# A change to a kernel

A Trainium2 kernel in Tile for eight cores. Each change is traced through the code before it is run; then its result is given, and at the end why.

## The inputs

From the reference program:

~~~python
D_MODEL = 1024
BATCH = 1
SEQ = 256
DEPTH = 2
DEC_BATCH = 1
DEC_SEQ = 1024
PAST_LEN = 512
GRID_W = 64
D_MIX = 2 * D_MODEL
A_INNER = D_MIX // 2
A_HEAD_DIM = 64
A_HEADS = A_INNER // A_HEAD_DIM
A_GROUPS = 4
A_HPG = A_HEADS // A_GROUPS
A_D_STATE = 128
A_GN = A_GROUPS * A_D_STATE
A_CONV = 4
A_CONV_CH = A_INNER + 2 * A_GN
A_CHUNK = 128
A_IN = A_INNER + A_CONV_CH + 2 * A_HEADS
B_CH = D_MIX // 2
B_CONV = 31
B_IN = 3 * B_CH
L0_IN = A_IN + B_IN
L0_OUT = A_INNER + B_CH
C_WIDTH = D_MIX
C_GROUPS = 16
C_GROUP_DIM = C_WIDTH // C_GROUPS
C_CHUNK = 128
L1_IN = 3 * C_WIDTH
ALPHA = (2 * DEPTH) ** 0.25
BETA = (8 * DEPTH) ** -0.25
LN_EPS = 1e-5
RMS_EPS = 1e-5
POS_BASE = 10000.0
kernel_name = "hybrid_ssd_conformer_gmlp_diffusion_step"
_first_inputs = setup_float32
_narrow_inputs = setup_float32
~~~

The reference program's inputs, by name, type and shape, before any split over the cores:

~~~text
x_prompt: bfloat16 [1, 256, 1024]
x_sample: bfloat16 [1, 1024, 1024]
state_ssd_fwd_l0: bfloat16 [1, 16, 64, 128]
state_ssd_bwd_l0: bfloat16 [1, 16, 64, 128]
c: bfloat16 [1, 1024]
c_ctx: bfloat16 [1024]
ada_w_l0: bfloat16 [1024, 3072]
ada_b_l0: bfloat16 [3072]
w_in_l0: bfloat16 [1024, 6176]
a_conv_w_l0: bfloat16 [4, 2048]
a_conv_b_l0: bfloat16 [2048]
a_dt_bias_f_l0: bfloat16 [16]
a_dt_bias_b_l0: bfloat16 [16]
a_log_f_l0: bfloat16 [16]
a_log_b_l0: bfloat16 [16]
a_d_l0: bfloat16 [16]
a_norm_w_l0: bfloat16 [1024]
b_conv_w_l0: bfloat16 [31, 1024]
b_conv_b_l0: bfloat16 [1024]
b_ln_g_l0: bfloat16 [1024]
b_ln_b_l0: bfloat16 [1024]
w_out_l0: bfloat16 [2048, 1024]
ln_g_l0: bfloat16 [1024]
ln_b_l0: bfloat16 [1024]
ada_w_l1: bfloat16 [1024, 3072]
ada_b_l1: bfloat16 [3072]
w_in_l1: bfloat16 [1024, 6144]
c_ln_g_l1: bfloat16 [2048]
c_ln_b_l1: bfloat16 [2048]
c_ws_l1: bfloat16 [16, 128, 128]
c_bs_l1: bfloat16 [16, 128]
w_out_l1: bfloat16 [2048, 1024]
ln_g_l1: bfloat16 [1024]
ln_b_l1: bfloat16 [1024]
~~~

## The kernel

This version passes the check below. Parts that the changes do not touch are left out, as marked.

~~~python
import numpy as np
# ... lines 2 to 7 stand in the diff
OP = mybir.AluOpType
RG = [list(range(8))]
ALPHA = 4.0 ** 0.25
EPS = 1e-5
CORES = ("core_a", "core_b", "hbm")
def input_shard_spec():
    return {
        "ada_w_l0": (None, CORES),
        "ada_w_l1": (None, CORES),
        "ada_b_l0": (CORES,),
        "ada_b_l1": (CORES,),
        "state_ssd_fwd_l0": (None, CORES, None, None),
        "state_ssd_bwd_l0": (None, CORES, None, None),
        "a_dt_bias_f_l0": (CORES,),
# ... lines 22 to 28 left out
def _bf(a):
    import jax.numpy as jnp
    return np.asarray(jnp.asarray(a, dtype=jnp.float32).astype(jnp.bfloat16))
def _consts():
# ... lines 33 to 35 left out
    le = (i[:, None] <= i[None, :])
    ge = (i[:, None] >= i[None, :])
    eye = (i[:, None] == i[None, :])
    masks = np.concatenate([gt, lt, le, ge, eye], axis=1).astype(np.float32)
# ... lines 40 to 50 left out
def kernel(tc, ins, outs):
    nc = tc.nc
    ins = {k: v[:] for k, v in ins.items()}
    outs = [o[:] for o in outs]
    pid = nc.partition_id()
# ... lines 56 to 58 left out
    def after(inst, *prev, sync=True):
        cls = mybir.DependencyClass.Sync if sync else mybir.DependencyClass.NoSync
        for p in prev:
            if p is not None:
                tc.add_manual_dep(inst.ins, p.ins.name, mybir.DependencyInfo(cls, mybir.DependencyReason.DATA), reason="order")
    def W(name, cols, w):
        return ins[name].rearrange("(k p) n -> p k n", p=128)[:, :, cols:cols + w]
    from contextlib import ExitStack
    es = ExitStack()
    with es:
        cp = es.enter_context(tc.sbuf_pool(name="const", bufs=1))
        pp = es.enter_context(tc.psum_pool(name="ps", bufs=1))
        sp = es.enter_context(tc.sbuf_pool(name="small", bufs=2))
        t1 = es.enter_context(tc.sbuf_pool(name="tok", bufs=1))
        wop = es.enter_context(tc.sbuf_pool(name="wo", bufs=1, side="right"))
        def ps(tag="mm", shape=(128, 512), dt=F32, bufs=3):
            return pp.tile(list(shape), dt, name=tag, tag=tag, bufs=bufs)
# ... lines 76 to 82 left out
        adab = [cp.tile([1, 384], BF, name=f"adab{l}") for l in range(2)]
        crow = cp.tile([16, 128], BF, name="crow")
        masks = cp.tile([128, 5, 128], BF, name="masks")
        M_GT, M_LT, M_LE, M_GE, EYE = (masks[:, m, :] for m in range(5))
        pos = ap.tile([80, 2048], BF, name="pos")
        w0 = xp.tile([128, 8, 900], BF, name="w0")
        wsrc = ins["w_in_l0"].rearrange("(k p) n -> p k n", p=128)
        bcol = pid // 2
        offs = [3104 + pid * 128, 4128 + pid * 128, 5152 + pid * 128, 1024 + pid * 128,
                2048 + bcol * 128, 2560 + bcol * 128, pid * 128]
        def load_w0(m, eng):
            eng.dma_start(out=w0[:, :, 128 * m:128 * m + 128], in_=wsrc[:, :, bass.ds(offs[m], 128)])
        xpr = ins["x_prompt"].rearrange("o (c p) n -> p (o c) n", p=128)
        xsa = ins["x_sample"].rearrange("o (c p) n -> p (o c) n", p=128)
        xtg = [ap.tile([128, n, 1024], BF, name=f"xtok{i}") for i, n in enumerate((2, 4, 4))]
        q_ = nc.sync
        q_.dma_start(out=adaw[0][:], in_=ins["ada_w_l0"].rearrange("(k p) n -> p k n", p=128))
        nc.scalar.dma_start(out=crow[0:8, :], in_=ins["c_ctx"].rearrange("(k p) -> k p", p=128))
        nc.scalar.dma_start(out=crow[8:16, :], in_=ins["c"].rearrange("o (k p) -> (o k) p", p=128))
        nc.scalar.dma_start(out=masks[:], in_=masks_d[:, :].rearrange("p (m f) -> p m f", m=5))
        nc.scalar.dma_start(out=adab[0][:], in_=ins["ada_b_l0"].rearrange("(o n) -> o n", o=1))
        q_.dma_start(out=xtg[0][:], in_=xpr)
        load_w0(3, q_)
        ones = cp.tile([128, 128], BF, name="ones")
        nc.vector.memset(ones[:], 1.0)
        vr = cp.tile([128, 128], BF, name="vr")
        nc.vector.memset(vr[:], 0.0)
        wbr = cp.tile([32, 128], BF, name="wbr")
        nc.vector.memset(wbr[:], 0.0)
        hrow = cp.tile([1, 10], BF, name="hrow")
        brow = cp.tile([1, 256], BF, name="brow")
        st_in = l0.tile([128, 2, 128], BF, name="st_in")
        cofs = [pid * 128, 1024 + bcol * 128, 1536 + bcol * 128]
        small = []
        for j, nm in enumerate(("a_dt_bias_f_l0", "a_dt_bias_b_l0", "a_log_f_l0", "a_log_b_l0", "a_d_l0")):
            small.append((hrow[:, 2 * j:2 * j + 2], ins[nm].rearrange("(o n) -> o n", o=1)))
        for j in range(3):
            small.append((vr[32 + 4 * j:36 + 4 * j, :], ins["a_conv_w_l0"][:, bass.ds(cofs[j], 128)]))
            small.append((vr[44 + j:45 + j, :], ins["a_conv_b_l0"][bass.ds(cofs[j], 128)].rearrange("(o n) -> o n", o=1)))
        for j in range(2):
            small.append((brow[:, 128 * j:128 * j + 128], ins["a_conv_b_l0"][bass.ds(cofs[j], 128)].rearrange("(o n) -> o n", o=1)))
        small.append((vr[47:48, :], ins["b_conv_b_l0"].rearrange("(o n) -> o n", o=1)))
        for j, nm in enumerate(("b_ln_g_l0", "b_ln_b_l0", "a_norm_w_l0", "ln_g_l0", "ln_b_l0", "ln_g_l1", "ln_b_l1")):
            small.append((vr[48 + 8 * j:56 + 8 * j, :], ins[nm].rearrange("(k p) -> k p", p=128)))
        small.append((vr[104:120, :], ins["c_ln_g_l1"].rearrange("(k p) -> k p", p=128)))
        for k4 in range(8):
            nj = 4 if k4 < 7 else 3
            small.append((wbr[4 * k4:4 * k4 + 4, 0:32 * nj].rearrange("q (j c) -> q j c", c=32),
                          ins["b_conv_w_l0"][4 * k4:4 * k4 + nj, :].rearrange("j (q c) -> q j c", c=32)))
# ... lines 132 to 160 left out
        o1024 = cp.tile([128, 128], BF, name="o1024")
# ... lines 162 to 164 left out
        zrow = cp.tile([1, 512], BF, name="zrow")
# ... lines 166 to 172 left out
        def adaln(l):
            pa = ps("pcs", (128, 6), bufs=2)
# ... lines 175 to 181 left out
            with tc.collective(replica_groups=RG, stream="s0", shared_outs=[al[:]], sems=1) as cc:
                inc = cc.remote_dma_broadcast_einops(al[:], mine[:], remote_sem=cc.sems[0], repeat="R p f -> S p R f")
                cc.wait_inc(cc.sems[0], inc, acquire=[al[:]])
# ... lines 185 to 191 left out
        def evac(out, in_):
            nev[0] += 1
            if nev[0] % 2:
                return nc.vector.tensor_copy(out, in_)
            return nc.scalar.activation(out, in_, ACT.Copy)
        sh0, sc0, ga0 = ada0
        TB = ((0, 256), (256, 512), (768, 512))
        def xT(gi):
# ... lines 200 to 210 left out
            for k in range(8):
                p = ps()
                nc.tensor.matmul(p[:], pos[:, 128 * k:128 * k + 128], pos[:, 1024 + t0 - 256:1024 + t0 + 256], start=True, stop=True, skip_group_check=True)
                for q in range(n // 128):
                    nc.tensor.matmul(p[:, 128 * q:128 * q + 128], xtg[gi][:, q, 128 * k:128 * k + 128], EYE,
                                     start=False, stop=True, skip_group_check=True)
                if k % 2:
                    nc.vector.tensor_scalar(hT[:, k, t0:t0 + n], p[:], sc0[:, k, 1:2], sh0[:, k, 1:2], OP.mult, OP.add)
                else:
                    nc.scalar.activation(hT[:, k, t0:t0 + n], p[:], ACT.Identity, scale=sc0[:, k, 1:2], bias=sh0[:, k, 1:2])
        xT(0)
        pv = ps("pcs", (128, 160), BF, bufs=2)
        nc.tensor.transpose(pv[:, 0:128], vr[:], EYE)
        nc.tensor.transpose(pv[:, 128:160], wbr[:], EYE[0:32, 0:32])
        vc = cp.tile([128, 160], F32, name="vc")
        nc.vector.tensor_copy(vc[:], pv[:])
        ph = ps("pcs", (128, 10), bufs=2)
        nc.tensor.matmul(ph[:], ones[0:1, :], hrow[:], start=True, stop=True)
        hb = cp.tile([128, 10], F32, name="hb")
        nc.vector.tensor_copy(hb[:], ph[:])
        dga = xp.tile([128, 12, 128], BF, name="dga")
        for k in range(12):
            nc.gpsimd.tensor_scalar(dga[:, k, :], EYE, vc[:, 32 + k:33 + k], None, OP.mult)
        dI = l0.tile([128, 2, 128], BF, name="dI")
        for h in range(2):
            nc.gpsimd.tensor_scalar(dI[:, h, :], EYE, hb[:, 8 + h:9 + h], None, OP.mult)
        q32 = cp.tile([128, 32], BF, name="q32")
        with nc.allow_low_precision("0/1"):
            nc.vector.tensor_reduce(q32[:], EYE.rearrange("p (b t) -> p t b", b=4), mybir.AxisListType.X, OP.add)
        dgb = xp.tile([128, 8, 4, 32], BF, name="dgb")
        wbh = cp.tile([128, 32], BF, name="wbh")
        nc.vector.tensor_scalar(wbh[:], vc[:, 128:160], 0.5, None, OP.mult)
        nc.gpsimd.tensor_tensor(dgb[:].rearrange("p k q c -> p (k q) c"), wbh[:].unsqueeze(2).broadcast_to([128, 32, 32]),
                                q32[:].unsqueeze(1).broadcast_to([128, 32, 32]), OP.mult)
        x0a = t1.tile([128, 8, 160], BF, name="xa", tag="xa", bufs=1)
        def own_tokens():
            for k0 in (0, 4):
                p = ps(shape=(128, 4, 128))
                for k in range(4):
                    cs = slice(128 * (k0 + k), 128 * (k0 + k) + 128)
                    nc.tensor.matmul(p[:, k, :], xo_s[:, cs], EYE, start=True, stop=False)
                    nc.tensor.matmul(p[:, k, :], pos[:, cs], sel_o[:], start=False, stop=True)
                nc.scalar.activation(x0a[:, k0:k0 + 4, 32:160], p[:], ACT.Copy, scale=ALPHA)
            p = ps(shape=(128, 8, 32))
            for k in range(8):
                nc.tensor.matmul(p[:, k, :], xo_p[:, 128 * k:128 * k + 128], EYE[0:32, 0:32], start=True, stop=True)
            nc.scalar.activation(x0a[:, :, 0:32], p[:], ACT.Copy, scale=ALPHA)
        def proj(m, t0, n):
            p = ps()
# ... lines 260 to 272 left out
        pdt = ps("pcs", (128, 10, 4), bufs=2)
# ... lines 274 to 281 left out
        def in_proj(t0, n):
            for j in range(3):
                p = proj(3 + j, t0, n)
                evac(raw[j][:, RO(t0):RO(t0) + n], p[:, 0:n])
            for c in range(t0 // 128, (t0 + n) // 128):
                for k in range(8):
                    nc.tensor.matmul(pdt[:, c, :], hT[:, k, 128 * c:128 * c + 128], w0[:, k, 896:900], start=(k == 0), stop=False)
                nc.tensor.matmul(pdt[:, c, :], ones[0:1, :], hrow[:, 0:4], start=False, stop=True)
        def conv4(t0, n):
            for j in (1, 2):
                p = ps()
# ... lines 293 to 295 left out
                last_silu.append(nc.scalar.activation(bcT[j - 1][:, t0:t0 + n], p[:, 0:n], ACT.Silu, bias=vc[:, 44 + j:45 + j]))
            for cp2 in range(t0 // 256, (t0 + n) // 256):
                p = ps(shape=(128, 2, 256))
                for q in range(2):
                    c = 2 * cp2 + q
                    o = RO(128 * c)
                    for j in range(2):
                        for k in range(4):
                            nc.tensor.matmul(p[:, q, 128 * j:128 * j + 128], raw[j][:, o + k - 2:o + k + 126], dga[:, 4 * j + k, :], start=(k == 0), stop=False)
                        nc.tensor.matmul(p[:, q, 128 * j:128 * j + 128], ones[0:1, :], brow[:, 128 * j:128 * j + 128], start=False, stop=True)
                last_silu.append(nc.scalar.activation(xsB[:, 2 * cp2:2 * cp2 + 2, :], p[:], ACT.Silu))
# ... lines 307 to 315 left out
        after(spl, *last_silu, sync=False)
        aneg = l0.tile([128, 4], F32, name="aneg")
        ae = nc.scalar.activation(aneg[:], hb[:, 4:8], ACT.Exp)
        after(ae, spl, sync=False)
        dta = l0.tile([128, 10, 4], F32, name="dta")
        nc.vector.scalar_tensor_tensor(dta[:], dt[:], -1.0, aneg[:].unsqueeze(1).broadcast_to([128, 10, 4]), OP.mult, OP.mult)
        own_tokens()
        ada1 = adaln(1)
        ada = [ada0, ada1]
        esa.close()
        wo0 = wop.tile([128, 16, 1024], BF, name="wo", tag="wo", bufs=1)
        so0 = ins["w_out_l0"].rearrange("(k p) n -> p k n", p=128)
        so1 = ins["w_out_l1"].rearrange("(k p) n -> p k n", p=128)
        s1 = ins["w_in_l1"].rearrange("(k p) n -> p k n", p=128)
        for q in range(4):
            nc.sync.dma_start(out=wo0[:, 4 * q:4 * q + 4, :], in_=so0[:, 4 * q:4 * q + 4, :])
        for k in range(8):
# ... lines 333 to 338 stand in the diff
        nc.gpsimd.memset(upad[:, 0:16], 0.0)
        nc.gpsimd.memset(upad[:, 272:288], 0.0)
        nc.gpsimd.memset(upad[:, 1312:1332], 0.0)
        gsrc = l0.tile([128, 8, 160], BF, name="gsrc")
        usrc = l0.tile([128, 8, 160], BF, name="usrc")
        uall = l0.tile([128, 8, 160], BF, name="uall")
        gall = l0.tile([128, 8, 160], BF, name="gall")
        sz = l0.tile([128, 1280], BF, name="sz")
        def tanh_of(p, n):
            th = sp.tile([128, 512], BF, name="th")
            after(nc.scalar.activation(th[:, 0:n], p[:, 0:n], ACT.Tanh, scale=0.5), spl, sync=False)
            return th
        def zp(i):
# ... lines 352 to 354 left out
            nc.vector.scalar_tensor_tensor(sz[:, t0:t0 + n], th[:, 0:n], 1.0, p[:, 0:n], OP.add, OP.mult)
        def glu(i):
# ... lines 357 to 359 left out
            nc.vector.scalar_tensor_tensor(upad[:, UO(t0):UO(t0) + n], th[:, 0:n], 1.0, p[:, 0:n], OP.add, OP.mult)
# ... lines 361 to 364 left out
        def conv31(i):
            t0, n = TB[i]
            p = ps()
# ... lines 368 to 371 left out
            nc.scalar.activation(a2a_view(usrc, t0, n), tokv(p[:, 0:n], t0, n), ACT.Identity, bias=vc[:, 47:48])
        def gatep(i):
# ... lines 374 to 376 left out
            nc.vector.scalar_tensor_tensor(a2a_view(gsrc, t0, n), tokv(th[:, 0:n], t0, n), 1.0, tokv(p[:, 0:n], t0, n), OP.add, OP.mult)
        def a2a_u():
            with tc.collective(replica_groups=RG, stream="u", shared_outs=[uall[:], gall[:]], sems=2) as cc:
                for k, (d, s) in enumerate(((uall, usrc), (gall, gsrc))):
                    inc = cc.remote_dma_broadcast_einops(d[:], s[:], remote_sem=cc.sems[k], rearrange="R p S f -> S p R f")
                    cc.wait_inc(cc.sems[k], inc, acquire=[d[:]])
# ... lines 383 to 385 left out
        pst = ps("pcs", (128, 2, 128), BF, bufs=2)
        for d in range(2):
            nc.tensor.transpose(pst[:, d, :], st_in[:, d, :], EYE)
        H, Hb = [None, None], [None, None]
        seen = set()
        def unit(d, c):
            e_col = 127 if d == 0 else 0
            cs = slice(128 * c, 128 * c + 128)
            first, last = {0: (0, 1), 1: (1, 0)}[d], {0: (1, 9), 1: (0, 2)}[d]
            if c == (0, 1)[d]:
                H[d] = Hb[d] = None
            if c == (2, 9)[d]:
                H[d] = S_.tile([128, 128], F32, name="H", tag=f"H{d}")
                nc.vector.tensor_copy(H[d][:], pst[:, d, :])
                Hb[d] = S_.tile([128, 128], BF, name="Hb", tag=f"Hb{d}")
                nc.vector.tensor_copy(Hb[d][:], pst[:, d, :])
            rh = S_.tile([128, 2, 128], BF, name="rh", tag="rh")
            nc.gpsimd.tensor_tensor(rh[:], masks[:, 2 + d, :].unsqueeze(1).broadcast_to([128, 2, 128]),
                                    dta[:, c, 2 * d:2 * d + 2].unsqueeze(2).broadcast_to([128, 2, 128]), OP.mult)
            p = ps("le", (128, 2, 2, 128), bufs=2)
            nc.tensor.matmul(p[:, 0], M_GT if d == 0 else M_LT, rh[:], start=True, stop=True)
            nc.tensor.matmul(p[:, 1], ones[:], rh[:], start=True, stop=True)
            LE = S_.tile([128, 2, 2, 128], BF, name="LE", tag="LE")
            nc.scalar.activation(LE[:], p[:], ACT.Exp)
            pcs = ps("pcs", (128, 2, 128), bufs=2)
            nc.tensor.matmul(pcs[:, 0, :], BT[:, cs], CT[:, cs], start=True, stop=True)
            cbm = S_.tile([128, 128], BF, name="cbm", tag="cbm")
            nc.vector.tensor_tensor(cbm[:], pcs[:, 0, :], masks[:, 2 + d, :], OP.mult)
            M = S_.tile([128, 2, 128], BF, name="M", tag="M")
            nc.vector.tensor_tensor(M[:], LE[:, 0], cbm[:].unsqueeze(1).broadcast_to([128, 2, 128]), OP.mult)
            ce = S_.tile([128, 2, 128], BF, name="ce", tag="ce")
            nc.vector.tensor_tensor(ce[:], LE[:, 1], CT[:, cs].unsqueeze(1).broadcast_to([128, 2, 128]), OP.mult)
            xs_c = xsB[:, c, 0:128].rearrange("p (h f) -> p h f", h=2)
            xd = S_.tile([128, 2, 64], BF, name="xd", tag="xd")
            nc.gpsimd.tensor_tensor(xd[:], xs_c, dt[:, c, 2 * d:2 * d + 2].unsqueeze(2).broadcast_to([128, 2, 64]), OP.mult)
            need_state = not (c == last[1])
            if need_state:
                xdd = S_.tile([128, 2, 64], BF, name="xdd", tag="xdd")
                nc.vector.tensor_tensor(xdd[:], xd[:], LE[:, 0, :, e_col].unsqueeze(2).broadcast_to([128, 2, 64]), OP.mult)
                nc.tensor.matmul(pcs[:, 1, :], xsB[:, c, 128:256], xdd[:].rearrange("p h f -> p (h f)"), start=True, stop=True)
            py = ps("py", (128, 128), bufs=1)
            second = c in seen
            seen.add(c)
            if second:
                nc.tensor.matmul(py[:], EYE, ypart[:, c, :], start=True, stop=True, skip_group_check=True)
            for h in range(2):
                o = py[64 * h:64 * h + 64, :]
                mm = [(xd[:, h, :], M[:, h, :])]
                if d == 0:
                    mm.append((xsB[:, c, 64 * h:64 * h + 64], dI[:, h, :]))
                if Hb[d] is not None:
                    mm.append((Hb[d][:, 64 * h:64 * h + 64], ce[:, h, :]))
                for n_, (a, b) in enumerate(mm):
                    nc.tensor.matmul(o, a, b, start=(n_ == 0 and not second), stop=(n_ == len(mm) - 1), skip_group_check=second)
            if second:
                nc.vector.tensor_tensor(a2a_view(ysrc, 128 * c, 128), tokv(py[:], 128 * c, 128), tokv(sz[:, cs], 128 * c, 128), OP.mult)
            else:
                nc.scalar.activation(ypart[:, c, :], py[:], ACT.Copy)
            if need_state:
                Hn = S_.tile([128, 128], F32, name="H", tag=f"H{d}")
                if H[d] is None:
                    nc.vector.tensor_copy(Hn[:], pcs[:, 1, :])
                else:
                    for h in range(2):
                        hs = slice(64 * h, 64 * h + 64)
                        nc.vector.scalar_tensor_tensor(Hn[:, hs], H[d][:, hs], LE[:, 1, h, e_col:e_col + 1], pcs[:, 1, hs], OP.mult, OP.add)
                if c == last[0]:
                    nc.gpsimd.tensor_copy(hfin[:, d, :], Hn[:])
                else:
                    Hb[d] = S_.tile([128, 128], BF, name="Hb", tag=f"Hb{d}")
                    nc.vector.tensor_copy(Hb[d][:], Hn[:])
                H[d] = Hn
        zp(0)
        for (d, c) in ((0, 0), (1, 1)):
            unit(d, c)
        glu(0)
        glu(1)
        for (d, c) in ((0, 1), (1, 0)):
            unit(d, c)
        glu(2)
        shifts()
        pf = ps("pcs", (128, 2, 128), BF, bufs=2)
        for d in range(2):
# ... lines 469 to 475 stand in the diff
            for fn, i in filler[2 * s_:2 * s_ + 2]:
# ... lines 477 to 482 stand in the diff
            inc = cc.remote_dma_broadcast_einops(yall[:], ysrc[:], remote_sem=cc.sems[0], rearrange="R p S f -> S p R f")
# ... lines 484 to 510 stand in the diff
            nc.vector.tensor_scalar(y[:].bitcast(I32), v.bitcast(I32), -0.5, float(0x5f3759df), OP.mult, OP.add)
            for it in range(3):
                nc.vector.tensor_tensor(a[:], v, y[:], OP.mult)
                nc.vector.scalar_tensor_tensor(a[:], a[:], -0.5, y[:], OP.mult, OP.mult)
                if it < 2:
                    y2 = pool.tile(shp, F32, name="nwy", tag="nwy", bufs=2)
                    nc.vector.scalar_tensor_tensor(y2[:], a[:], 1.5, y[:], OP.add, OP.mult)
# ... lines 518 to 546 stand in the diff
        nc.vector.tensor_scalar(hq[:], vc[:, 48:64], 0.25, None, OP.mult)
        uth = t0p.tile([128, 8, 160], BF, name="uth")
        for b in range(8):
            nc.scalar.activation(uth[:, b, :], ub[:, b, :], ACT.Tanh, scale=hg[:, b:b + 1], bias=hg[:, 8 + b:9 + b])
            nc.vector.tensor_scalar(ub[:, b, :], ub[:, b, :], hq[:, b:b + 1], hq[:, 8 + b:9 + b], OP.mult, OP.add)
# ... lines 552 to 558 stand in the diff
            p = ps("le", (128, 2, 160), bufs=2)
            for q in range(2):
# ... lines 561 to 598 stand in the diff
        sh1, sc1, ga1 = ada[1]
        lng, lnb = vc[:, 72:80], vc[:, 80:88]
        mg = t1.tile([128, 8, 2], F32, name="mg")
        mb = t1.tile([128, 8, 2], F32, name="mb")
        nc.gpsimd.tensor_tensor(mg[:], sc1[:], lng.unsqueeze(2).broadcast_to([128, 8, 2]), OP.mult)
        nc.gpsimd.tensor_tensor(mb[:], sc1[:], lnb.unsqueeze(2).broadcast_to([128, 8, 2]), OP.mult)
# ... lines 605 to 642 stand in the diff
                nc.tensor.matmul(pvp[32 * b:32 * b + 32, :], h1[:, k, 0:32], w1[1][:, k, 512 * b:512 * b + 512], start=(k == 0), stop=(k == 7),
                                 tile_position=(0, 32 * b))
        bst = l1.tile([128, 6], F32, name="bst")
        nc.vector.bn_stats(bst[:], pvp[:])
        mvp = l1.tile([128, 2], F32, name="mvp")
        nc.vector.bn_aggr(mvp[:], bst[:])
        mm2 = l1.tile([128, 2], F32, name="mm2")
        nc.vector.tensor_copy(mm2[:, 0:1], mvp[:, 0:1])
        nc.vector.scalar_tensor_tensor(mm2[:, 1:2], mvp[:, 0:1], mvp[:, 0:1], mvp[:, 1:2], OP.mult, OP.add)
        qs = l1.tile([128, 4, 32], F32, name="qs")
        nc.vector.tensor_scalar(qs[:], q32[:].unsqueeze(1).broadcast_to([128, 4, 32]), 0.25, None, OP.mult)
        pq = ps("pcs", (128, 2), bufs=2)
        nc.tensor.matmul(pq[:], qs[:].rearrange("p b t -> p (b t)"), mm2[:], start=True, stop=True)
        mq = l1.tile([128, 2], F32, name="mq")
        nc.vector.tensor_copy(mq[:], pq[:])
        vq = l1.tile([128, 2], F32, name="vq")
        nc.vector.tensor_tensor(vq[:, 0:1], mq[:, 0:1], mq[:, 0:1], OP.mult)
        nc.vector.tensor_tensor(vq[:, 0:1], mq[:, 1:2], vq[:, 0:1], OP.subtract)
        nc.vector.tensor_scalar(vq[:, 0:1], vq[:, 0:1], 0.0, EPS, OP.max, OP.add)
        rsqrt(vq[:, 1:2], vq[:, 0:1], l1, True)
        vhp = l1.tile([128, 512], BF, name="vhp")
        nc.vector.tensor_scalar(vhp[:], pvp[:], mq[:, 0:1], vq[:, 1:2], OP.subtract, OP.mult)
        vdram = nc.dram_tensor("vprompt", [8 * 128 * 512], BF)
        vd = vdram[:]
        vmine = nc.dram_tensor("vmine", [128 * 512], BF)
        nc.sync.dma_start(out=vmine[:].rearrange("(p f) -> p f", p=128), in_=vhp[:])
# ... lines 669 to 684 stand in the diff
            pvs.append(p)
        mvs = l1.tile([128, 2], F32, name="mvs")
        nc.vector.bn_aggr(mvs[:], bs4[:].rearrange("p b s -> p (b s)"))
        rs_ = l1.tile([128, 2], F32, name="rs_")
        nc.vector.tensor_scalar(rs_[:, 1:2], mvs[:, 1:2], EPS, None, OP.add)
        rsqrt(rs_[:, 0:1], rs_[:, 1:2], l1, True)
        nc.vector.scalar_tensor_tensor(rs_[:, 1:2], mvs[:, 0:1], -1.0, rs_[:, 0:1], OP.mult, OP.mult)
        for b in range(4):
            if b % 2:
                nc.vector.tensor_scalar(vh[:, 512 * b:512 * b + 512], pvs[b][:], mvs[:, 0:1], rs_[:, 0:1], OP.subtract, OP.mult)
            else:
                nc.scalar.activation(vh[:, 512 * b:512 * b + 512], pvs[b][:], ACT.Identity, scale=rs_[:, 0:1], bias=rs_[:, 1:2])
        ug = l1.tile([128, 16, 160], BF, name="ug")
        trip = [(0, 3), (3, 3), (6, 3), (9, 3), (12, 3), (15, 1)]
        for (b0, nb) in trip:
            pg = ps("mm", (128, 3, 160))
            for b in range(nb):
                for k in range(8):
                    nc.tensor.matmul(pg[:, b, :], w1[2][:, k, 128 * (b0 + b):128 * (b0 + b) + 128], h1[:, k, :], start=(k == 0), stop=(k == 7))
            sg = sp.tile([128, 3, 160], BF, name="sg")
            nc.scalar.activation(sg[:, 0:nb, :], pg[:, 0:nb, :], ACT.Silu)
            pu = ps("mm", (128, 3, 160))
            for b in range(nb):
                for k in range(8):
                    nc.tensor.matmul(pu[:, b, :], w1[0][:, k, 128 * (b0 + b):128 * (b0 + b) + 128], h1[:, k, :], start=(k == 0), stop=(k == 7))
            nc.vector.tensor_tensor(ug[:, b0:b0 + nb, :], pu[:, 0:nb, :], sg[:, 0:nb, :], OP.mult)
        ss = l1.tile([128, 16, 160], BF, name="ss")
        for (b0, nb) in trip:
            p = ps("le", (128, 3, 160), bufs=2)
            for b in range(nb):
                gi = b0 + b
                nc.tensor.matmul(p[:, b, 32:160], vh[:, 128 * gi:128 * gi + 128], wT[:, gi, :], start=True, stop=True)
# ... lines 717 to 740 stand in the diff
~~~

## The check

Each version is built for the chip and then run in the instruction-level simulator with its race detector on. The run must end, and the outputs must be finite and agree with the reference within bounds. A version can fail by a data race, a semaphore race, a deadlock, NaN or inf, wrong values, a read of memory that it has not written, or a refusal by the build. The simulator fills memory that was never written with NaN and refuses most reads of bytes that still belong to an earlier tile. Tile gives a tile its slot at its first write; tiles of one tag take their slots in the order in which the code first writes them, while other ready work may be reordered; a deadlock over slots is found when the kernel is built.

## Change 1, to the kernel above

~~~diff
--- before.py
+++ after.py
@@ -2,6 +2,8 @@
 from concourse import mybir
 import concourse.bass as bass
 import concourse.tile as tile
+from concourse.libnrt import PhysicalAddress, logical_to_physical_core_id
+from concourse.replica_groups import get_dma_mask_from_physical
 BF = mybir.dt.bfloat16
 F32 = mybir.dt.float32
 ACT = mybir.ActivationFunctionType
@@ -333,6 +335,31 @@
             nc.vector.tensor_scalar(wo0[:, k, :], wo0[:, k, :], vc[:, 64 + k:65 + k], None, OP.mult)
         esS = ExitStack()
         S_ = esS.enter_context(tc.sbuf_pool(name="ssd", bufs=3, reuse_waits="tile"))
+        ws = S_.tile([128, 16, 128], BF, name="ws", bufs=1)
+        nc.sync.dma_start(out=ws[:], in_=ins["c_ws_l1"].rearrange("g i j -> i g j"))
+        bB = S_.tile([128, 2048], BF, name="bB", bufs=1)
+        nc.sync.dma_start(out=bB[:], in_=ins["c_ln_b_l1"].rearrange("(o n) -> o n", o=1).broadcast_to([128, 2048]))
+        bs = S_.tile([16, 128], BF, name="bs", bufs=1)
+        nc.sync.dma_start(out=bs[:], in_=ins["c_bs_l1"])
+        wT = cp.tile([128, 16, 128], BF, name="wT")
+        sb_ = cp.tile([128, 16, 160], BF, name="sbias")
+        wTp = cp.tile([128, 16, 32], BF, name="wTp")
+        poff = (pid % 4) * 32
+        def spatial_weights():
+            for q in range(2):
+                p = ps("le", (128, 8, 128), BF, bufs=2)
+                for b in range(8):
+                    nc.tensor.transpose(p[:, b, :], ws[:, 8 * q + b, :], EYE)
+                evac(wT[:, 8 * q:8 * q + 8, :], p[:])
+            nc.gpsimd.tensor_copy(wTp[:], wT[:, :, bass.ds(poff, 32)])
+            for q in range(4):
+                p = ps("pcs", (128, 4, 128), bufs=2)
+                for b in range(4):
+                    gi = 4 * q + b
+                    nc.tensor.matmul(p[:, b, :], bB[:, 128 * gi:128 * gi + 128], wT[:, gi, :], start=True, stop=False)
+                    nc.tensor.matmul(p[:, b, :], EYE[0:16, gi:gi + 1].broadcast_to([16, 128]), bs[:], start=False, stop=True)
+                evac(sb_[:, 4 * q:4 * q + 4, 32:160], p[:])
+            nc.gpsimd.tensor_copy(sb_[:, :, 0:32], sb_[:, :, bass.ds(poff + 32, 32)])
         upad = xp.tile([128, 1332], BF, name="upad")
         U4 = xp.tile([128, 4, 1328], BF, name="U4")
         UO = lambda t0: 16 + t0 if t0 < 256 else 288 + t0 - 256
@@ -469,7 +496,7 @@
             nc.tensor.transpose(pf[:, d, :], hfin[:, d, :], EYE)
         hmine = l0.tile([128, 2, 128], BF, name="hmine")
         nc.scalar.activation(hmine[:], pf[:], ACT.Copy)
-        filler = [(zp, 1), (zp, 2), (gatep, 0), (gatep, 1), (gatep, 2), (conv31, 0), (conv31, 1), (conv31, 2)]
+        filler = [(gatep, 0), (gatep, 1), (gatep, 2), (zp, 1), (zp, 2), (conv31, 0), (conv31, 1), (conv31, 2)]
         for s_ in range(8):
             unit(0, 2 + s_)
             unit(1, 9 - s_)
@@ -477,6 +504,7 @@
                 fn(i)
             if s_ == 3:
                 a2a_u()
+        spatial_weights()
         yall = l0.tile([128, 8, 160], BF, name="yall")
         hall = l0.tile([128, 8, 256], BF, name="hall")
         with tc.collective(replica_groups=RG, stream="s2", shared_outs=[yall[:], hall[:]], sems=2) as cc:
@@ -484,27 +512,22 @@
             cc.wait_inc(cc.sems[0], inc, acquire=[yall[:]])
             inc = cc.remote_dma_broadcast_einops(hall[:], hmine[:].rearrange("p d n -> p (d n)"), remote_sem=cc.sems[1], repeat="R p f -> S p R f")
             cc.wait_inc(cc.sems[1], inc, acquire=[hall[:]])
-        for d in range(2):
-            nc.sync.dma_start(out=outs[2 + d].rearrange("o h p n -> (o h p) n").rearrange("(r q) n -> q r n", q=128),
-                              in_=hall[:, :, 128 * d:128 * d + 128])
         esS.close()
         esx.close()
         t0p = es0.enter_context(tc.sbuf_pool(name="t0", bufs=1, reuse_waits="tile"))
         w1p = es.enter_context(tc.sbuf_pool(name="w1v", bufs=1, side="right", reuse_waits="tile"))
         w1 = [None] * 3
-        def load_w1(b, pool):
+        def load_w1(b, pool, behind=None):
             w1[b] = pool.tile([128, 8, 2048], BF, name=f"w1_{b}", tag=f"w1_{b}", bufs=1)
             for k in range(0, 8, 2):
-                nc.sync.dma_start(out=w1[b][:, k:k + 2, :], in_=s1[:, k:k + 2, 2048 * b:2048 * b + 2048])
+                after(nc.sync.dma_start(out=w1[b][:, k:k + 2, :], in_=s1[:, k:k + 2, 2048 * b:2048 * b + 2048]), behind)
         load_w1(1, w1p)
-        def rsqrt(out, v, pool, newton):
+        def rsqrt(out, v, pool, newton=False):
             shp = list(v.shape)
             if not newton:
                 t = pool.tile(shp, F32, name="rq", tag="rq", bufs=1)
-                i = nc.scalar.activation(t[:], v, ACT.Sqrt)
-                with nc.allow_low_precision("bf16 factor"):
-                    nc.vector.reciprocal(out, t[:])
-                return i
+                nc.scalar.activation(t[:], v, ACT.Ln)
+                return nc.scalar.activation(out, t[:], ACT.Exp, scale=-0.5)
             y = pool.tile(shp, F32, name="nwy", tag="nwy", bufs=2)
             a = pool.tile(shp, F32, name="nwa", tag="nwa", bufs=1)
             I32 = mybir.dt.int32
@@ -518,29 +541,29 @@
                     y = y2
                 else:
                     nc.vector.scalar_tensor_tensor(out, a[:], 1.5, y[:], OP.add, OP.mult)
-        def stats(src, sq, pool, newton=False):
-            p = ps("le", (128, 2, 160), bufs=2)
-            for b in range(8):
-                nc.tensor.matmul(p[:, 0, :], o1024[:], src[:, b, :], start=(b == 0), stop=(b == 7))
-            for b in range(8):
-                nc.tensor.matmul(p[:, 1, :], o1024[:], sq[:, b, :], start=(b == 0), stop=(b == 7))
-            mean = pool.tile([128, 160], F32, name="mean", tag="mean", bufs=1)
-            nc.vector.tensor_copy(mean[:], p[:, 0, :])
-            m2 = pool.tile([128, 160], F32, name="m2", tag="m2", bufs=1)
-            nc.vector.tensor_tensor(m2[:], mean[:], mean[:], OP.mult)
+        def rstd_mr(p, n, pool, newton=False):
+            m2 = pool.tile([128, n], F32, name="m2", tag="m2", bufs=1)
+            nc.scalar.activation(m2[:], p[:, 0, :], ACT.Square)
             nc.vector.tensor_tensor(m2[:], p[:, 1, :], m2[:], OP.subtract)
-            rstd = pool.tile([128, 160], BF, name="rstd", tag="rstd", bufs=1)
+            rstd = pool.tile([128, n], BF, name="rstd", tag="rstd", bufs=1)
             nc.vector.tensor_scalar(m2[:], m2[:], 0.0, EPS, OP.max, OP.add)
             rsqrt(rstd[:], m2[:], pool, newton)
-            return mean, rstd
-        def bc8(t):
-            return t[:].unsqueeze(1).broadcast_to([128, 8, 160])
+            mr = pool.tile([128, n], BF, name="mr", tag="mr", bufs=1)
+            nc.vector.tensor_tensor(mr[:], p[:, 0, :], rstd[:], OP.mult)
+            return rstd, mr
+        def bc(t, nb):
+            return t[:].unsqueeze(1).broadcast_to([128, nb, t.shape[-1]])
         usq = t0p.tile([128, 8, 160], BF, name="sq", tag="sq")
         nc.gpsimd.tensor_tensor(usq[:], uall[:], uall[:], OP.mult)
-        mean, rstd = stats(uall, usq, t0p, newton=True)
+        pst = ps("le", (128, 2, 160), bufs=2)
+        for b in range(8):
+            nc.tensor.matmul(pst[:, 0, :], o1024[:], uall[:, b, :], start=(b == 0), stop=(b == 7))
+        for b in range(8):
+            nc.tensor.matmul(pst[:, 1, :], o1024[:], usq[:, b, :], start=(b == 0), stop=(b == 7))
+        rstd, mr = rstd_mr(pst, 160, t0p, newton=True)
         ub = t0p.tile([128, 8, 160], BF, name="ub")
-        nc.vector.tensor_tensor(ub[:], uall[:], bc8(mean), OP.subtract)
-        nc.vector.tensor_tensor(ub[:], ub[:], bc8(rstd), OP.mult)
+        nc.vector.tensor_tensor(ub[:], uall[:], bc(rstd, 8), OP.mult)
+        nc.vector.tensor_tensor(ub[:], ub[:], bc(mr, 8), OP.subtract)
         hg = t0p.tile([128, 16], F32, name="hg")
         nc.vector.tensor_scalar(hg[:], vc[:, 48:64], 0.5, None, OP.mult)
         hq = t0p.tile([128, 16], F32, name="hq")
@@ -552,7 +575,8 @@
         nc.vector.tensor_tensor(ub[:], ub[:], gall[:], OP.mult)
         nc.vector.scalar_tensor_tensor(ub[:], uth[:], 1.0, ub[:], OP.add, OP.mult)
         ysq = t0p.tile([128, 8, 160], BF, name="sq", tag="sq")
-        nc.vector.tensor_tensor(ysq[:], yall[:], yall[:], OP.mult)
+        yfirst = nc.vector.tensor_tensor(ysq[:, 0:4, :], yall[:, 0:4, :], yall[:, 0:4, :], OP.mult)
+        nc.scalar.activation(ysq[:, 4:8, :], yall[:, 4:8, :], ACT.Square)
         yr = t0p.tile([128, 4, 160], BF, name="yr")
         yv = t0p.tile([128, 4, 160], F32, name="yv")
         for gg in range(2):
@@ -561,38 +585,50 @@
                 for b in range(2):
                     nc.tensor.matmul(p[:, q, :], o256[:], ysq[:, 4 * gg + 2 * q + b, :], start=(b == 0), stop=(b == 1))
             nc.vector.tensor_scalar(yv[:, 2 * gg:2 * gg + 2, :], p[:], 4 * EPS, None, OP.add)
-        rsqrt(yr[:], yv[:], t0p, False)
+        rsqrt(yr[:], yv[:], t0p)
         yn = t0p.tile([128, 8, 160], BF, name="yn")
         nc.vector.tensor_tensor(yn[:].rearrange("p (g b) t -> p g b t", g=4), yall[:].rearrange("p (g b) t -> p g b t", g=4),
                                 yr[:].unsqueeze(2).broadcast_to([128, 4, 2, 160]), OP.mult)
-        def out_ln(wo, kin, x_res, gate, pool):
-            groups = ((0, 3), (3, 3), (6, 2))
+        def out_ln(wo, kin, x_res, gate, pool, c0, n, groups, tags, newton=False):
             accs = []
             for gi, (b0, nb) in enumerate(groups):
-                p = pp.tile([128, 3, 160], F32, name="acc", tag="mm", bufs=3)
-                nc.tensor.matmul(p[:, 0:nb, :], zrow[:, 0:128], zrow[:, 0:160 * nb], start=True, stop=True, skip_group_check=True)
+                p = pp.tile([128, nb, n], F32, name="acc", tag=tags[gi][0], bufs=tags[gi][1])
+                nc.tensor.matmul(p[:], zrow[:, 0:128], zrow[:, 0:n * nb], start=True, stop=True, skip_group_check=True)
                 accs.append((p, b0, nb))
-            for ki, (kt, kk, wk) in enumerate(kin):
-                for (p, b0, nb) in accs:
+            r = pool.tile([128, 8, n], BF, name="r", tag="r", bufs=2)
+            sq = pool.tile([128, 8, n], BF, name="sq", tag="sq", bufs=1)
+            pst = ps("le", (128, 2, n), bufs=2)
+            nc.tensor.matmul(pst[:], zrow[:, 0:128], zrow[:, 0:2 * n], start=True, stop=True, skip_group_check=True)
+            h = len(kin) // 2
+            for (p, b0, nb), ks in [(a, kin[0:h]) for a in accs] + [(a, kin[h:]) for a in accs]:
+                last = ks[-1] is kin[-1]
+                for i, (kt, kk, wk) in enumerate(ks):
                     for b in range(nb):
-                        nc.tensor.matmul(p[:, b, :], wo[:, wk, 128 * (b0 + b):128 * (b0 + b) + 128], kt[:, kk, :],
-                                         start=False, stop=(ki == len(kin) - 1), skip_group_check=True)
-            r = pool.tile([128, 8, 160], BF, name="r", tag="r", bufs=1)
-            for (p, b0, nb) in accs:
+                        nc.tensor.matmul(p[:, b, :], wo[:, wk, 128 * (b0 + b):128 * (b0 + b) + 128], kt[:, kk, c0:c0 + n],
+                                         start=False, stop=(last and i == len(ks) - 1), skip_group_check=True)
+                if not last:
+                    continue
                 for b in range(nb):
                     for (a, z, cnd) in ((0, 32, 0), (32, 160, 1)):
-                        nc.vector.scalar_tensor_tensor(r[:, b0 + b, a:z], p[:, b, a:z], gate[:, b0 + b, cnd:cnd + 1], x_res[:, b0 + b, a:z], OP.mult, OP.add)
-            sq = pool.tile([128, 8, 160], BF, name="sq", tag="sq", bufs=1)
-            nc.vector.tensor_tensor(sq[:], r[:], r[:], OP.mult)
-            mean, rstd = stats(r, sq, pool)
-            nc.vector.tensor_tensor(r[:], r[:], bc8(mean), OP.subtract)
-            nc.vector.tensor_tensor(r[:], r[:], bc8(rstd), OP.mult)
-            return r
-        xh = out_ln(wo0, [(ub, k, 8 + k) for k in range(8)] + [(yn, k, k) for k in range(8)], x0a, ga0, t1)
+                        a, z = max(a, c0), min(z, c0 + n)
+                        if a < z:
+                            nc.vector.scalar_tensor_tensor(r[:, b0 + b, a - c0:z - c0], p[:, b, a - c0:z - c0], gate[:, b0 + b, cnd:cnd + 1],
+                                                           x_res[:, b0 + b, a:z], OP.mult, OP.add)
+                nc.scalar.activation(sq[:, b0:b0 + nb, :], r[:, b0:b0 + nb, :], ACT.Square)
+                for b in range(b0, b0 + nb):
+                    nc.tensor.matmul(pst[:, 0, :], o1024[:], r[:, b, :], start=False, stop=(b == 7), skip_group_check=True)
+                for b in range(b0, b0 + nb):
+                    nc.tensor.matmul(pst[:, 1, :], o1024[:], sq[:, b, :], start=False, stop=(b == 7), skip_group_check=True)
+            return (r, *rstd_mr(pst, n, pool, newton))
+        G3 = ((0, 3), (3, 3), (6, 2))
+        xh, rstd, mr = out_ln(wo0, [(ub, k, 8 + k) for k in range(8)] + [(yn, k, k) for k in range(8)], x0a, ga0, t1, 0, 160, G3, [("mm", 3)] * 3)
         es0.close()
         w1q = es.enter_context(tc.sbuf_pool(name="w1q", bufs=1, side="right", reuse_waits="tile"))
-        load_w1(2, w1q)
-        load_w1(0, w1q)
+        load_w1(2, w1q, yfirst)
+        load_w1(0, w1q, yfirst)
+        for d in range(2):
+            nc.scalar.dma_start(out=outs[2 + d].rearrange("o h p n -> (o h p) n").rearrange("(r q) n -> q r n", q=128),
+                                in_=hall[:, :, 128 * d:128 * d + 128])
         wo1 = wop.tile([128, 16, 1024], BF, name="wo", tag="wo", bufs=1)
         for q in range(4):
             nc.sync.dma_start(out=wo1[:, 4 * q:4 * q + 4, :], in_=so1[:, 4 * q:4 * q + 4, :])
@@ -605,38 +641,18 @@
         nc.gpsimd.tensor_tensor(mb[:], mb[:], sh1, OP.add)
         h1 = t1.tile([128, 8, 160], BF, name="h1")
         x1a = t1.tile([128, 8, 160], BF, name="xa", tag="xa", bufs=1)
-        for k in range(8):
-            for (a, z, cnd) in ((0, 32, 0), (32, 160, 1)):
-                nc.vector.tensor_scalar(h1[:, k, a:z], xh[:, k, a:z], mg[:, k, cnd:cnd + 1], mb[:, k, cnd:cnd + 1], OP.mult, OP.add)
+        for k0 in range(0, 8, 2):
+            ks = slice(k0, k0 + 2)
+            nc.vector.tensor_tensor(xh[:, ks, :], xh[:, ks, :], bc(rstd, 2), OP.mult)
+            nc.vector.tensor_tensor(xh[:, ks, :], xh[:, ks, :], bc(mr, 2), OP.subtract)
+            for k in (k0, k0 + 1):
+                for (a, z, cnd) in ((0, 32, 0), (32, 160, 1)):
+                    nc.vector.tensor_scalar(h1[:, k, a:z], xh[:, k, a:z], mg[:, k, cnd:cnd + 1], mb[:, k, cnd:cnd + 1], OP.mult, OP.add)
         lnga = t1.tile([128, 16], F32, name="lnga")
         nc.gpsimd.tensor_scalar(lnga[:], vc[:, 72:88], ALPHA, None, OP.mult)
         for k in range(8):
             nc.gpsimd.tensor_scalar(x1a[:, k, :], xh[:, k, :], lnga[:, k:k + 1], lnga[:, 8 + k:9 + k], OP.mult, OP.add)
         l1 = es.enter_context(tc.sbuf_pool(name="l1", bufs=1, reuse_waits="tile"))
-        ws = l1.tile([128, 16, 128], BF, name="ws", tag="a")
-        nc.scalar.dma_start(out=ws[:], in_=ins["c_ws_l1"].rearrange("g i j -> i g j"))
-        bB = l1.tile([128, 2048], BF, name="bB", tag="b")
-        nc.scalar.dma_start(out=bB[:], in_=ins["c_ln_b_l1"].rearrange("(o n) -> o n", o=1).broadcast_to([128, 2048]))
-        bs = l1.tile([1, 2048], BF, name="bs")
-        nc.scalar.dma_start(out=bs[:], in_=ins["c_bs_l1"].rearrange("g i -> (g i)").rearrange("(o n) -> o n", o=1))
-        wT = l1.tile([128, 16, 128], BF, name="wT")
-        for q in range(2):
-            p = ps("le", (128, 8, 128), BF, bufs=2)
-            for b in range(8):
-                nc.tensor.transpose(p[:, b, :], ws[:, 8 * q + b, :], EYE)
-            evac(wT[:, 8 * q:8 * q + 8, :], p[:])
-        sb_ = l1.tile([128, 16, 160], BF, name="sbias")
-        wTp = l1.tile([128, 16, 32], BF, name="wTp")
-        poff = (pid % 4) * 32
-        nc.gpsimd.tensor_copy(wTp[:], wT[:, :, bass.ds(poff, 32)])
-        for q in range(4):
-            p = ps("pcs", (128, 4, 128), bufs=2)
-            for b in range(4):
-                gi = 4 * q + b
-                nc.tensor.matmul(p[:, b, :], bB[:, 128 * gi:128 * gi + 128], wT[:, gi, :], start=True, stop=False)
-                nc.tensor.matmul(p[:, b, :], ones[0:1, :], bs[:, 128 * gi:128 * gi + 128], start=False, stop=True)
-            evac(sb_[:, 4 * q:4 * q + 4, 32:160], p[:])
-        nc.gpsimd.tensor_copy(sb_[:, :, 0:32], sb_[:, :, bass.ds(poff + 32, 32)])
         pvp = ps("py", (128, 512), bufs=1)
         for k in range(8):
             for b in range(4):
@@ -669,16 +685,16 @@
         with tc.collective(replica_groups=RG, stream="s3", shared_outs=[vd], sems=1) as cc:
             inc = cc.remote_dma_broadcast_einops(vd, vmine[:], remote_sem=cc.sems[0], repeat="R c -> S (R c)")
             cc.wait_inc(cc.sems[0], inc, acquire=[vd])
-        vp = l1.tile([128, 4, 512], BF, name="vp", tag="b")
+        vp = l1.tile([128, 4, 512], BF, name="vp")
         vview = vd.rearrange("(c r b t f) -> c r t b f", c=2, r=4, b=4, t=32)
         cidx = pid // 4
         for q in range(4):
             nc.sync.dma_start(out=vp[32 * q:32 * q + 32, :, :], in_=vview[bass.ds(cidx, 1), q].squeeze(0) if False else vview[bass.ds(cidx, 1), q].rearrange("c t b f -> (c t) b f"))
-        vh = l1.tile([128, 2048], BF, name="vh", tag="a")
+        vh = l1.tile([128, 2048], BF, name="vh")
         pvs = []
         bs4 = l1.tile([128, 4, 6], F32, name="bs4")
         for b in range(4):
-            p = ps() if b < 3 else ps("pcs", bufs=2)
+            p = ps("le" if b < 2 else "pcs", bufs=2)
             for k in range(8):
                 nc.tensor.matmul(p[:], h1[:, k, 32:160], w1[1][:, k, 512 * b:512 * b + 512], start=(k == 0), stop=(k == 7))
             nc.vector.bn_stats(bs4[:, b, :], p[:])
@@ -717,24 +733,42 @@
                 nc.tensor.matmul(p[:, b, 0:32], vp[:, gi // 4, 128 * (gi % 4):128 * (gi % 4) + 128], wTp[:, gi, :], start=True, stop=True)
                 nc.vector.scalar_tensor_tensor(ss[:, gi, :], p[:, b, :], vc[:, 104 + gi:105 + gi], sb_[:, gi, :], OP.mult, OP.add)
             nc.vector.tensor_tensor(ug[:, b0:b0 + nb, :], ug[:, b0:b0 + nb, :], ss[:, b0:b0 + nb, :], OP.mult)
-        xf = out_ln(wo1, [(ug, k, k) for k in range(16)], x1a, ga1, t1)
-        xo = l1.tile([128, 8, 160], BF, name="xo")
-        for k in range(8):
-            nc.vector.tensor_scalar(xo[:, k, :], xf[:, k, :], vc[:, 88 + k:89 + k], vc[:, 96 + k:97 + k], OP.mult, OP.add)
-        pts = ps("le", (128, 8, 128), BF, bufs=2)
-        ptp = ps("le", (128, 8, 128), BF, bufs=2)
-        for k in range(8):
-            nc.tensor.transpose(pts[:, k, :], xo[:, k, 32:160], EYE)
-            nc.tensor.transpose(ptp[0:32, k, :], xo[:, k, 0:32], EYE)
-        fs = l1.tile([128, 1024], BF, name="fs")
-        fp = l1.tile([32, 1024], BF, name="fp")
-        nc.vector.tensor_copy(fs[:], pts[:].rearrange("p k f -> p (k f)"))
-        nc.scalar.activation(fp[:], ptp[0:32].rearrange("p k f -> p (k f)"), ACT.Copy)
-        fsa = w1p.tile([128, 8, 1024], BF, name="fsa", tag="w1_1", bufs=1)
+        fsa = w1p.tile([64, 8, 1024], BF, name="fsa", tag="w1_1", bufs=1)
         fpa = w1q.tile([32, 8, 1024], BF, name="fpa", tag="w1_2", bufs=1)
-        with tc.collective(replica_groups=RG, stream="s0", shared_outs=[fsa[:], fpa[:]], sems=2) as cc:
-            for k, (d, s) in enumerate(((fpa, fp), (fsa, fs))):
-                inc = cc.remote_dma_broadcast_einops(d[:], s[:], remote_sem=cc.sems[k], repeat="R p f -> S p R f")
-                cc.wait_inc(cc.sems[k], inc, acquire=[d[:]])
-        nc.sync.dma_start(out=outs[0].rearrange("o (r p) f -> p (o r) f", r=8), in_=fpa[:])
-        nc.scalar.dma_start(out=outs[1].rearrange("o (r p) f -> p (o r) f", r=8), in_=fsa[:])
+        def finish(c0, n, dsts, tags, stream):
+            xf, rstd, mr = out_ln(wo1, [(ug, k, k) for k in range(16)], x1a, ga1, t1, c0, n, ((0, 4), (4, 4)), tags)
+            nc.vector.tensor_tensor(xf[:], xf[:], bc(rstd, 8), OP.mult)
+            nc.vector.tensor_tensor(xf[:], xf[:], bc(mr, 8), OP.subtract)
+            for k in range(8):
+                nc.vector.tensor_scalar(xf[:, k, :], xf[:, k, :], vc[:, 88 + k:89 + k], vc[:, 96 + k:97 + k], OP.mult, OP.add)
+            srcs = []
+            for i, (d, a, z, w) in enumerate(dsts):
+                pt = ps("py" if i else "le", (128, 8, 128), BF, bufs=1 if i else 2)
+                for k in range(8):
+                    nc.tensor.transpose(pt[0:z - a, k, :], xf[:, k, a - c0:z - c0], EYE)
+                f = l1.tile([z - a, 1024], BF, name=f"f{a}")
+                if i:
+                    nc.scalar.activation(f[:], pt[0:z - a].rearrange("p k f -> p (k f)"), ACT.Copy)
+                else:
+                    nc.vector.tensor_copy(f[:], pt[0:z - a].rearrange("p k f -> p (k f)"))
+                srcs.append(f)
+            with tc.collective(replica_groups=RG, stream=stream, shared_outs=[d[:] for (d, *_) in dsts], sems=len(dsts)) as cc:
+                for arm in tc.SwitchCoreId([mybir.EngineType.Pool], n=128):
+                    rank = arm.logical % 8
+                    phys = [logical_to_physical_core_id(arm.logical - rank + r_, arm.node_id_4, trn_type="TRN2") for r_ in range(8)]
+                    tgt = PhysicalAddress.from_phys(phys[0], node_id=arm.node_id_4)
+                    masks_ = [get_dma_mask_from_physical(p_, phys[0]) for p_ in phys]
+                    mask = masks_[rank]
+                    for k, ((d, a, z, w), f) in enumerate(zip(dsts, srcs)):
+                        cc.remote_dma(d[:, rank, :], f[:], remote_sem=cc.sems[k], pid=tgt.pnc, routing_id=tgt.rid, dma_engine_mask=mask)
+                    if rank == 0:
+                        for k, (d, a, z, w) in enumerate(dsts):
+                            cc.wait_inc(cc.sems[k], sum(bin(m_).count("1") for m_ in masks_), acquire=[d[:]])
+            for k, (d, a, z, w) in enumerate(dsts):
+                nc.sync.dma_start(out=w, in_=d[:])
+        o1 = outs[1].rearrange("o (r p) f -> p (o r) f", r=8)
+        fsb = w1q.tile([64, 8, 1024], BF, name="fsb", tag="w1_0", bufs=1)
+        for t_ in (fsa, fpa, fsb):
+            nc.gpsimd.memset(t_[:].bitcast(F32), 0.0)
+        finish(0, 96, [(fpa, 0, 32, outs[0].rearrange("o (r p) f -> p (o r) f", r=8)), (fsa, 32, 96, o1[0:64])], [("mm", 3)] * 2, "f0")
+        finish(96, 64, [(fsb, 96, 160, o1[64:128])], [("mm", 3), ("pcs", 2)], "f1")
~~~

### Trace

1. The hunks in order.
 - Imports: helpers for core ids and for the DMA mask.
 - Setup: `ws`, `bB`, `bs` move to `S_` (bufs=1), and `wT`, `sb_`, `wTp` to `cp`; `spatial_weights` uses tags `le` and `pcs`; `bs` becomes [16,128].
 - `filler`: `gatep` goes before `zp`. `spatial_weights()` is called after the eight trips.
 - The DMAs that read `hall` move to the scalar queue, after `es0.close()`.
 - `load_w1` gains `behind`. `rsqrt` uses Ln and Exp.
 - `stats` becomes `rstd_mr`, giving `rstd` and `mr`; `ysq` is split over two engines.
 - `out_ln` takes a token range and tags, with `r` at bufs=2.
 - `h1` is computed after scaling by pairs. The old weight block leaves `l1`; `vp` and `vh` lose their tags; `pvs` takes `le` and `pcs`.
 - Output: `fsa`, `fpa`, `fsb`, two `finish` calls, and sends to one core.

2. Is the moved bias product the same? `EYE[0:16, gi:gi+1].broadcast_to([16, 128])` is stationary with K=16, M=128, and each column is the unit vector gi. The product is `bs[gi, n]` on every output partition. The old form multiplied ones by row gi, so the values agree. Each `p[:, b, :]` is 512 bytes and four fill one bank. Group b finishes before the next `start=True`, which by the Trainium skill's page on PSUM clears bits and not data. At gi=15 the slice `EYE[0:16, 15:16]` is within bounds.

3. Are the new tiles written before use? `ws`, `bB` and `bs` are loaded by DMA in the setup hunk. `wT` is evacuated in two halves before `wTp` reads it. `sb_[:, :, 32:160]` is filled over q=0..3 before the copy to `0:32`; with `poff` at most 96 that copy reads up to column 160. `esS.close()` follows the call, and the three surviving tiles are in `cp`.

4. Does the new filler order starve a unit of `sz`? Trip 0 runs gatep 0 and 1; trip 1 gatep 2 and zp 1; trip 2 zp 2 and conv31 0; trip 3 conv31 1 and 2, then `a2a_u()`. The first second visit is in trip 4: `unit(0, 6)`, since 6 was seen by `unit(1, 6)` in trip 3. It reads `sz` from token 768, written by zp 2 in trip 2. `unit(1, 5)` reads 640, from zp 1. Trip 7's units, c=9 and c=2, are covered too. `usrc` and `gsrc` are complete before `a2a_u`.

5. `hall` is read after `es0.close()`. Does it still hold its data? It is a tile of `l0`, whose opening line is among the lines left out; `es0` may well contain it. New pools `w1q` and `l1` then may cover its bytes. Tile's release of a tile depends on all its accessors, generated after the trace, and the read is traced. The `w1q` loads sit on the sync queue and the `hall` reads on scalar, so a load waiting for that release does not block the read on its own queue. The printed lines do not show a closed pool refusing a read, so this stays a residual risk.

6. `rsqrt` by logarithm: Ln then Exp with scale -0.5 gives v to the power -1/2. The argument is at least EPS in `rstd_mr` and 4·EPS for `yv`, so neither zero nor a negative number reaches Ln. The bf16 result is coarser than the function error.

7. `rstd_mr` has one PSUM input per VectorE instruction: `p[:, 1, :]` with `m2`, and `p[:, 0, :]` with `rstd`. The skill's limit of one PSUM tensor input holds. Algebra: x·rstd − mean·rstd equals the old result.

8. `out_ln` in PSUM. `p[:]` is cleared by a zero matmul with `start=True` over `n * nb` columns: 480 in layer 0, 384 and 256 in the finishes, all at most 512. `pst` is cleared over `2 * n`, at most 320. Later matmuls use `start=False` and accumulate, so interleaved sums in one bank do not clear each other. Layer 0 holds three `mm` banks and one `le`. Finish 1 holds one `mm`, one `pcs`, one `le`. Banks total 3+2+2+1 = 8 as before. The two halves of `kin` give each accumulator all 16 products.

9. Token ranges. For c0=0, n=96 the pairs give 0:32 and 32:96. For c0=96, n=64 the first pair becomes (96, 32) and is skipped, and the second 96:160 goes to columns 0:64. The destinations are 32 prompt rows, 64 sample rows to `o1[0:64]`, and 64 to `o1[64:128]`, which matches 160 tokens.

10. Slot order in `t1`. `r` has two slots: the first is `xh`, read until `x1a`; finish 1 takes it again as the third use, after those reads. `rstd`, `mr`, `m2` have one slot each, whose readers in finish 0 precede finish 1. No wait runs backwards.

11. `pvs` holds two `le` and two `pcs` banks until `vh` is written. Between them only `bn_stats` and small SBUF work run. The gate loop uses `mm`, and the `ss` loop takes `le` after `vh`. No cycle.

12. The final sends. `fsa`, `fpa` and `fsb` take the slots of `w1_1`, `w1_2`, `w1_0`, whose last readers are traced earlier. All three are memset before either collective, so cores other than rank 0 output zeros, not unwritten bytes. Each core writes `d[:, rank, :]` on the target, eight disjoint slices. Rank 0 waits for the sum of the eight mask bit counts, and each sender uses its own mask of that list. Could a peer's send land before rank 0's memset? The memset is an earlier write of a declared `shared_outs` tile, and a collective's ready signals are what its peers wait for. Each destination has its own semaphore. Zeros on the other cores matter only if those outputs are compared; the deliberate fill suggests one core's are taken, though no printed line says it.

13. `load_w1(2, w1q, yfirst)` waits for a VectorE instruction that depends on `yall`, not on `w1`; no cycle.

14. Weighing. No certain fault was found. The riskiest access is the send into `fsa`, closed by the ready signals of `shared_outs` and `cc.wait_inc(...)` on rank 0; next is the late read of `hall`, closed by releases that depend on all accessors. Forecast: it passes, with residual doubt on those two and on outputs of cores 1 to 7.

Verdict before the run: it passes the check (chance of passing: 62 in 100).

### Result

The version passed the check.

## Why change 1 passed

A near version deadlocked:

~~~text
concourse.bass_interp.DeadlockException: Deadlock detected!
 Core 3 deadlocked waiting for Sem108 (collective_7_88), sem=0 is_ge 128 in instruction I-7094
 Core 3 deadlocked waiting for Sem97 (barrier_Pool_Activation_PE_DVE_SP_release), sem=0 is_ge 1 in instruction I-6310
 Core 4 deadlocked wait
~~~

From that version to this one:

~~~diff
--- before.py
+++ after.py
@@ -756,14 +756,19 @@
                 for arm in tc.SwitchCoreId([mybir.EngineType.Pool], n=128):
                     rank = arm.logical % 8
-                    tgt = PhysicalAddress.from_phys(logical_to_physical_core_id(arm.logical - rank, arm.node_id_4, trn_type="TRN2"), node_id=arm.node_id_4)
-                    mask = get_dma_mask_from_physical(arm.pa.phys, tgt.phys)
+                    phys = [logical_to_physical_core_id(arm.logical - rank + r_, arm.node_id_4, trn_type="TRN2") for r_ in range(8)]
+                    tgt = PhysicalAddress.from_phys(phys[0], node_id=arm.node_id_4)
+                    masks_ = [get_dma_mask_from_physical(p_, phys[0]) for p_ in phys]
+                    mask = masks_[rank]
                     for k, ((d, a, z, w), f) in enumerate(zip(dsts, srcs)):
                         cc.remote_dma(d[:, rank, :], f[:], remote_sem=cc.sems[k], pid=tgt.pnc, routing_id=tgt.rid, dma_engine_mask=mask)
-                for k, (d, a, z, w) in enumerate(dsts):
-                    cc.wait_inc(cc.sems[k], 8 * bin(mask).count("1"), acquire=[d[:]])
+                    if rank == 0:
+                        for k, (d, a, z, w) in enumerate(dsts):
+                            cc.wait_inc(cc.sems[k], sum(bin(m_).count("1") for m_ in masks_), acquire=[d[:]])
             for k, (d, a, z, w) in enumerate(dsts):
                 nc.sync.dma_start(out=w, in_=d[:])
         o1 = outs[1].rearrange("o (r p) f -> p (o r) f", r=8)
         fsb = w1q.tile([64, 8, 1024], BF, name="fsb", tag="w1_0", bufs=1)
+        for t_ in (fsa, fpa, fsb):
+            nc.gpsimd.memset(t_[:].bitcast(F32), 0.0)
         finish(0, 96, [(fpa, 0, 32, outs[0].rearrange("o (r p) f -> p (o r) f", r=8)), (fsa, 32, 96, o1[0:64])], [("mm", 3)] * 2, "f0")
         finish(96, 64, [(fsb, 96, 160, o1[64:128])], [("mm", 3), ("pcs", 2)], "f1")
~~~

The riskiest place is the final gather. Every core sends only to `phys[0]`, so on the other seven cores no send of this gather increments these semaphores.

The near version called `cc.wait_inc(cc.sems[k], 8 * bin(mask).count("1"), acquire=[d[:]])` after the arms, so on every core. The message shows core 3 waiting on `collective_7_88`, `sem=0 is_ge 128`. 128 is 8 × 16, eight times one mask's bits, and the sends are addressed to rank 0 alone. The barrier wait printed beside it is likely a consequence.

The change puts the declaration under `if rank == 0:` inside the arm. Here `cc.wait_inc` only declares a count for the acquired buffer. Readers of the acquired buffer after the join wait for the largest total over the arms, and the join pads the other arms up to it. So the later `nc.sync.dma_start(out=w, in_=d[:])` can run on all eight cores, and the kernel-end wait is met too.

The total now sums each sender's own mask, `sum(bin(m_).count("1") for m_ in masks_)`, instead of eight times one mask.

On the other seven cores that DMA reads a buffer no peer writes. The added `nc.gpsimd.memset(t_[:].bitcast(F32), 0.0)` supplies those bytes. What would happen without the memset, with the wait repaired, was not run.

On a chip. No chip run of this version is shown, and a pass in the simulator leaves that open.

The trace in hindsight. Step 12 decided it: one target, memset tiles and a wait announced only by rank 0. It left a gap: it never asked how the output DMA, which stands after the join, gets past the semaphore on the other seven cores. The join's padding does that.

Step 4 is false in "The first second visit is in trip 4". `unit(0, 1)` before the loop already visits chunk 1 again after `unit(1, 1)`, and `unit(1, 0)` repeats chunk 0. Both read `sz` below token 256, written by `zp(0)`, so its conclusion stands. Step 8's "480 in layer 0" holds for two of the three groups; the third, `(6, 2)`, clears 320 columns, which is still within 512.

The pass settles, for the check, the doubts about the late `hall` read, whose pool line is left out, and the zeros on cores 1 to 7.

To carry over. When an all-to-all result becomes a gather to one core, check that the count is announced only in the arm of the core that receives it, and that the other cores' copies of the buffer are written before a later read common to all cores.
